# Unrolling the two layers in Python, carrying the last half-norm of a layer into the next feed-forward, and waiting per hidden chunk before the down projection

A Trainium2 kernel in raw Bass, reviewed for correctness before it was run.

## The reference

~~~python
import math
import jax, jax.numpy as jnp
from jax import lax
import numpy as np
D_MODEL = 1024
BATCH = 1
SEQ = 128
DEPTH = 2
DEC_BATCH = 1
DEC_SEQ = 512
PAST_LEN = 128
GRID_W = 64
HEAD_DIM = 64
NA_HEADS = 8
NA_WIDTH = NA_HEADS * HEAD_DIM
FNET_GROUPS = 4
FNET_GROUP_DIM = 128
FNET_WIDTH = FNET_GROUPS * FNET_GROUP_DIM
WIN_ROWS = 8
WIN_COLS = 16
D_FF = 2816
N_SUB = 3
N_MOD = 3 * N_SUB
IN_WIDTH = 3 * NA_WIDTH + FNET_WIDTH + 2 * D_MODEL
Q_BLOCK = 128
ATTN_SCALE = HEAD_DIM ** -0.5
ALPHA = (2 * DEPTH) ** 0.25
BETA = (8 * DEPTH) ** -0.25
LN_EPS = 1e-5
NEG_INF = -1e30
kernel_name = 'hybrid_fnet_natten_macaron_deepnorm_step'
def _layer_norm(x, g, b):
    xf = x.astype(jnp.float32)
    mu = jnp.mean(xf, axis=-1, keepdims=True)
    var = jnp.mean(jnp.square(xf - mu), axis=-1, keepdims=True)
    y = (xf - mu) * lax.rsqrt(var + LN_EPS)
    return (y * g.astype(jnp.float32) + b.astype(jnp.float32)).astype(x.dtype)
def _mods(cvec, w_ada, b_ada):
    m = jax.nn.silu(cvec) @ w_ada + b_ada
    return m.reshape(cvec.shape[0], 1, N_MOD, D_MODEL)
def _modulate(x, mods, i):
    return x * (1.0 + mods[:, :, 3 * i + 1]) + mods[:, :, 3 * i]
def _post_norm(x, y, mods, i, res_w, ln_g, ln_b):
    return _layer_norm(ALPHA * x + res_w * mods[:, :, 3 * i + 2] * y, ln_g[i], ln_b[i])
def _swiglu(u, w_up, w_down):
    a, g = jnp.split(u @ w_up, 2, axis=-1)
    return (jax.nn.silu(g) * a) @ w_down
def _ffn_sublayer(x, mods, i, w_up, w_down, ln_g, ln_b):
    y = _swiglu(_modulate(x, mods, i), w_up, w_down)
    return _post_norm(x, y, mods, i, 0.5, ln_g, ln_b)
def _heads(t):
    b_, l_ = t.shape[:2]
    return t.reshape(b_, l_, NA_HEADS, HEAD_DIM).transpose(0, 2, 1, 3)
def _merge_heads(o):
    b_, _, l_, _ = o.shape
    return o.transpose(0, 2, 1, 3).reshape(b_, l_, NA_WIDTH)
def _project_in(u, w_in):
    z = u @ w_in
    cuts = [NA_WIDTH, 2 * NA_WIDTH, 3 * NA_WIDTH, 3 * NA_WIDTH + FNET_WIDTH,
            3 * NA_WIDTH + FNET_WIDTH + D_MODEL]
    q, k, v, f, g_a, g_b = jnp.split(z, cuts, axis=-1)
    return _heads(q) * ATTN_SCALE, _heads(k), _heads(v), f, g_a, g_b
def _fourier_mix(f):
    b_, l_ = f.shape[:2]
    fg = f.reshape(b_, l_, FNET_GROUPS, FNET_GROUP_DIM).transpose(0, 2, 1, 3).astype(jnp.float32)
    y = jnp.fft.fft2(fg, norm='ortho').real
    return y.transpose(0, 2, 1, 3).reshape(b_, l_, FNET_WIDTH).astype(f.dtype)
def _merge_branches(f, o_na, g_a, g_b, w_fourier, w_na_out, w_out):
    branch_a = _fourier_mix(f) @ w_fourier
    branch_b = _merge_heads(o_na) @ w_na_out
    return (jax.nn.sigmoid(g_a) * branch_a + jax.nn.sigmoid(g_b) * branch_b) @ w_out
def _context_attention(q, k, v):
    b_, h_, lc, hd = q.shape
    nblk = lc // Q_BLOCK
    qb = q.reshape(b_, h_, nblk, Q_BLOCK, hd).transpose(2, 0, 1, 3, 4)
    def one_block(qi):
        s = jnp.einsum('bhqd,bhkd->bhqk', qi, k).astype(jnp.float32)
        p = jax.nn.softmax(s, axis=-1).astype(v.dtype)
        return jnp.einsum('bhqk,bhkd->bhqd', p, v)
    o = lax.map(one_block, qb)
    return o.transpose(1, 2, 0, 3, 4).reshape(b_, h_, lc, hd)
def _neighbourhood_attention(q, k, v, k_ctx, v_ctx, rpb):
    b_, h_, l_, hd = q.shape
    rows = l_ // GRID_W
    kr = min(WIN_ROWS, rows)
    qg = q.reshape(b_, h_, rows, GRID_W, hd)
    kg = k.reshape(b_, h_, rows, GRID_W, hd)
    vg = v.reshape(b_, h_, rows, GRID_W, hd)
    r_idx = jnp.arange(rows)
    r0 = jnp.clip(r_idx - kr // 2, 0, rows - kr)
    key_rows = r0[:, None] + jnp.arange(kr)[None, :]
    k_band = jnp.take(kg, key_rows, axis=2)
    v_band = jnp.take(vg, key_rows, axis=2)
    c_idx = jnp.arange(GRID_W)
    c0 = jnp.clip(c_idx - WIN_COLS // 2, 0, GRID_W - WIN_COLS)
    col_ok = (c_idx[None, :] >= c0[:, None]) & (c_idx[None, :] < c0[:, None] + WIN_COLS)
    dr = key_rows - r_idx[:, None] + (WIN_ROWS - 1)
    dc = jnp.clip(c_idx[None, :] - c_idx[:, None] + (WIN_COLS - 1), 0, 2 * WIN_COLS - 2)
    bias = rpb[:, dr[:, None, :, None], dc[None, :, None, :]].astype(jnp.float32)
    s_win = jnp.einsum('bhrqd,bhrkcd->bhrqkc', qg, k_band).astype(jnp.float32) + bias[None]
    s_win = jnp.where(col_ok[:, None, :], s_win, NEG_INF)
    s_ctx = jnp.einsum('bhrqd,bhjd->bhrqj', qg, k_ctx).astype(jnp.float32)
    n_win = kr * GRID_W
    s = jnp.concatenate([s_win.reshape(b_, h_, rows, GRID_W, n_win), s_ctx], axis=-1)
    p = jax.nn.softmax(s, axis=-1).astype(v.dtype)
    p_win = p[..., :n_win].reshape(b_, h_, rows, GRID_W, kr, GRID_W)
    p_ctx = p[..., n_win:]
    o = (jnp.einsum('bhrqkc,bhrkcd->bhrqd', p_win, v_band)
         + jnp.einsum('bhrqj,bhjd->bhrqd', p_ctx, v_ctx))
    return o.reshape(b_, h_, l_, hd)
def setup_inputs(seed: int = 0) -> dict:
    key = jax.random.key(seed)
    ks = jax.random.split(key, 20)
    nrm = lambda k_, shape, s: jax.random.normal(k_, shape, jnp.float32) * s
    return {
        'x_prompt': nrm(ks[0], (BATCH, SEQ, D_MODEL), 1.0),
        'x_sample': nrm(ks[1], (DEC_BATCH, DEC_SEQ, D_MODEL), 1.0),
        'cache_k': nrm(ks[2], (DEC_BATCH, DEPTH, NA_HEADS, PAST_LEN, HEAD_DIM), 1.0),
        'cache_v': nrm(ks[3], (DEC_BATCH, DEPTH, NA_HEADS, PAST_LEN, HEAD_DIM), 1.0),
        'c': nrm(ks[4], (DEC_BATCH, D_MODEL), 1.0),
        'c_ctx': nrm(ks[5], (D_MODEL,), 1.0),
        'w_ada': nrm(ks[6], (DEPTH, D_MODEL, N_MOD * D_MODEL), 0.5 * D_MODEL ** -0.5),
        'b_ada': nrm(ks[7], (DEPTH, N_MOD * D_MODEL), 0.01),
        'ln_g': 1.0 + nrm(ks[8], (DEPTH, N_SUB, D_MODEL), 0.01),
        'ln_b': nrm(ks[9], (DEPTH, N_SUB, D_MODEL), 0.01),
        'w_ff1_up': nrm(ks[10], (DEPTH, D_MODEL, 2 * D_FF), D_MODEL ** -0.5),
        'w_ff1_down': nrm(ks[11], (DEPTH, D_FF, D_MODEL), BETA * D_FF ** -0.5),
        'w_in': nrm(ks[12], (DEPTH, D_MODEL, IN_WIDTH), D_MODEL ** -0.5),
        'rpb': nrm(ks[13], (DEPTH, NA_HEADS, 2 * WIN_ROWS - 1, 2 * WIN_COLS - 1), 0.02),
        'w_fourier': nrm(ks[14], (DEPTH, FNET_WIDTH, D_MODEL), BETA * FNET_WIDTH ** -0.5),
        'w_na_out': nrm(ks[15], (DEPTH, NA_WIDTH, D_MODEL), BETA * NA_WIDTH ** -0.5),
        'w_out': nrm(ks[16], (DEPTH, D_MODEL, D_MODEL), BETA * D_MODEL ** -0.5),
        'w_ff2_up': nrm(ks[17], (DEPTH, D_MODEL, 2 * D_FF), D_MODEL ** -0.5),
        'w_ff2_down': nrm(ks[18], (DEPTH, D_FF, D_MODEL), BETA * D_FF ** -0.5),
    }
def reference(x_prompt, x_sample, cache_k, cache_v, c, c_ctx, w_ada, b_ada, ln_g, ln_b,
              w_ff1_up, w_ff1_down, w_in, rpb, w_fourier, w_na_out, w_out, w_ff2_up, w_ff2_down):
    y_p = x_prompt
    y_s = x_sample
    k_list, v_list = [], []
    for l in range(DEPTH):
        m_ctx = _mods(c_ctx[None, :], w_ada[l], b_ada[l])
        m_lat = _mods(c, w_ada[l], b_ada[l])
        y_p = _ffn_sublayer(y_p, m_ctx, 0, w_ff1_up[l], w_ff1_down[l], ln_g[l], ln_b[l])
        q, k, v, f, g_a, g_b = _project_in(_modulate(y_p, m_ctx, 1), w_in[l])
        o = _context_attention(q, k, v)
        mix = _merge_branches(f, o, g_a, g_b, w_fourier[l], w_na_out[l], w_out[l])
        y_p = _post_norm(y_p, mix, m_ctx, 1, 1.0, ln_g[l], ln_b[l])
        y_p = _ffn_sublayer(y_p, m_ctx, 2, w_ff2_up[l], w_ff2_down[l], ln_g[l], ln_b[l])
        k_list.append(k)
        v_list.append(v)
        y_s = _ffn_sublayer(y_s, m_lat, 0, w_ff1_up[l], w_ff1_down[l], ln_g[l], ln_b[l])
        q, k, v, f, g_a, g_b = _project_in(_modulate(y_s, m_lat, 1), w_in[l])
        o = _neighbourhood_attention(q, k, v, cache_k[:, l], cache_v[:, l], rpb[l])
        mix = _merge_branches(f, o, g_a, g_b, w_fourier[l], w_na_out[l], w_out[l])
        y_s = _post_norm(y_s, mix, m_lat, 1, 1.0, ln_g[l], ln_b[l])
        y_s = _ffn_sublayer(y_s, m_lat, 2, w_ff2_up[l], w_ff2_down[l], ln_g[l], ln_b[l])
    new_k = jnp.stack(k_list, axis=1)
    new_v = jnp.stack(v_list, axis=1)
    return (y_p, y_s, new_k, new_v)
_drawn_inputs = setup_inputs
def setup_inputs(seed=0):
    import zlib
    import numpy as np
    out = dict(_drawn_inputs(seed))
    spreads = {}
    factors = {'cache_k': 8.0, 'cache_v': 8.0, 'b_ada': 4.264, 'rpb': 8.0, 'w_na_out': 3.68}
    for name, (base, spread) in spreads.items():
        noise = np.random.default_rng([zlib.crc32(name.encode()), seed]).standard_normal(out[name].shape)
        drawn = base * np.exp(spread * noise) if base else spread * noise
        out[name] = __import__('jax').numpy.asarray(drawn.astype(out[name].dtype))
    for name, factor in factors.items():
        out[name] = (out[name] * factor).astype(out[name].dtype)
    return out
~~~

## The kernel before

This version passed the check below.

Parts that the change does not touch are left out, as marked.

~~~python
import numpy as np
from contextlib import ExitStack
import concourse.bass as bass
import concourse.mybir as mybir
F32 = mybir.dt.float32
F32R = mybir.dt.float32r
BF16 = mybir.dt.bfloat16
ALU = mybir.AluOpType
ACT = mybir.ActivationFunctionType
AX_X = mybir.AxisListType.X
P = 128
D = 1024
KD = D // P
DEPTH = 2
LAT, CTX = 512, 128
T = LAT + CTX
HT = T // 2
FF = 2816
HEADS, HD = 8, 64
NA = HEADS * HD
GRID_W, ROWS = 64, LAT // 64
WIN = 16
ATTN_SCALE = HD ** -0.5
ALPHA = (2 * DEPTH) ** 0.25
LN_EPS = 1e-5
NEG = -1e30
GROUPS = (8, 8, 6)
QTILE = 16
QB = GRID_W // QTILE
WCOLS = 32
KEY0 = (0, 8, 24, 32)
VTILES = ((0, 1), (4, 5), (5, 6), (2, 3))
BIAS_KIND = (0, 1, 1, 2)
BIAS_OFF = (16, 8, 0)
TW = 48
RW = 64
SEGS = (((0, HT, 0),), ((HT, LAT, 0), (LAT, T, 1)))
ADA_SUB = 3 * KD
TILES = 102
USES = 264
FIRST_ADA = 2 * KD
class Count:
    def __init__(self, sem, per_layer, first=0):
        self.sem, self.per_layer, self.first = sem, per_layer, first
        self.base, self.n = first, 0
    def at(self, back=0):
        return self.base + (self.n - back)
    def next(self, k=1):
        self.n += k
        return self.at()
def over(eng, trips, steps, body, met):
    met()
    kept = [(c, c.base, c.n) for c, _ in steps]
    with eng.Fori(0, trips) as i:
        for c, s in steps:
            c.base, c.n = eng.snap(c.at() + i * s), 0
        body(i)
        for c, s in steps:
            assert c.n == s, (c.sem, c.n, s)
    for (c, base, n), (_, s) in zip(kept, steps):
        c.base, c.n = base, n + trips * s
def over_layers(eng, counts, body):
    with eng.Fori(0, DEPTH) as layer:
        for c in counts:
            c.base, c.n = eng.snap(layer * c.per_layer + c.first), 0
        body(layer)
        for c in counts:
            assert c.n == c.per_layer, (c.sem, c.n, c.per_layer)
    for c in counts:
        c.base, c.n = c.first + DEPTH * c.per_layer, 0
def build(nc, a):
    ctx = ExitStack()
    with ctx:
        def sb(name, shape, dt=F32):
            return ctx.enter_context(nc.sbuf_tensor(name, shape, dt))
        def sem(name):
            return ctx.enter_context(nc.semaphore(name))
        X = sb("X", [P, KD, T])
        Uh = sb("Uh", [P, KD, T], F32R)
# ... lines 80 to 123 left out
        V = at("V", 32768, [P, 9, 256])
        G = at("G", 41984, [P, 4, ROWS, TW])
# ... lines 126 to 128 left out
        PT = at("PT", 58880, [P, 3, 384])
# ... lines 130 to 147 left out
        psum = ctx.enter_context(nc.psum_tensor("psum", [P, 8, 512], F32))
# ... lines 149 to 194 left out
        def pe_met():
            nc.tensor.sem_inc(s_stands["pe"], 1)
        def act_met():
            nc.scalar.sem_inc(s_stands["act"], 1)
        def dve_met():
# ... lines 200 to 212 left out
        def _(sp):
            for q in range(4):
                n = FIRST_ADA // 4
                sp.dma_start(ada0[:, q * n:(q + 1) * n, :],
                             a["ada"][q * n:(q + 1) * n].rearrange("c p k -> p c k")).then_inc(s_ada0[q], 16)
            for k in range(KD):
                sp.dma_start(X[:, k, :], a["xT"][k]).then_inc(s_x, 16)
            sp.dma_start(cst[:, :, :], a["dft_small"]).then_inc(s_cst, 16)
            sp.dma_start(ident[:, :], a["eye"]).then_inc(s_cst, 16)
            sp.dma_start(lng[:, :], a["lng"]).then_inc(s_cst, 16)
            sp.dma_start(lnb[:, :], a["lnb"]).then_inc(s_cst, 16)
            for s in range(2):
                sp.dma_start(w_raw[:, s, :, :], a["wstream"][s]).then_inc(s_wload[s], 16)
# ... lines 226 to 229 left out
            with sp.Fori(1, DEPTH * TILES // 2) as j:
                for s in range(2):
                    sp.wait_ge(s_wsplit, j * 2 + (s - 1))
                    sp.dma_start(w_raw[:, s, :, :], a["wstream"][j * 2 + s]).then_inc(s_wload[s], 16)
            sp.wait_ge(s_y, DEPTH * PER_LAYER["y"])
            for k in range(KD):
                sp.dma_start(a["yT"][k], X[:, k, :]).then_inc(s_out, 16)
# ... lines 237 to 250 left out
        def _(pe):
            C = make("tile use full h u mean sum sqsum var att p pt ptc o mix mrg".split(), u=0)
            tile, use = C["tile"], C["use"]
            slot = [0]
            def products(out, left, right, first, last):
                (lh, ll), (rh, rl) = left, right
                pe.matmul(out, lh, rh, start=first, stop=False)
# ... lines 258 to 277 left out
            use_no = [0]
            def next_use():
                pe.wait_ge(s_free, use.at(3))
                use.next()
                use_no[0] += 1
                return use_no[0] - 1
            def all_evacuated():
                pe.wait_ge(s_free, use.at())
            def filled(mm):
                mm.then_inc(s_full, 1)
                C["full"].next()
            def stationary(tiles, outs, moving, nk):
                for k in range(nk):
                    wh, wl = tiles.block()
                    wh, wl = wh[:, 0, :], wl[:, 0, :]
                    for i, (out, mv) in enumerate(zip(outs, moving)):
                        rh, rl = mv(k)
                        m1 = pe.matmul(out, wh, rh, start=(k == 0), stop=False)
                        tiles.started(m1)
                        pe.matmul(out, wh, rl, start=False, stop=False)
                        mm = pe.matmul(out, wl, rh, start=False, stop=(k == nk - 1))
                return mm
            def half(th, tl, h):
                return lambda k: (th[:, k, h * HT:(h + 1) * HT], tl[:, k, h * HT:(h + 1) * HT])
            def mean_of(u):
                pe.wait_ge(s_sum, C["sum"].next())
                h = halves["sum"]
                pe.matmul(bank(u, 0, 0, HT), ones[:, :], halves["mem"][3][:, h, :], start=True,
                          stop=True).then_inc(s_mean, 1)
                C["mean"].next()
            def variance_of(u):
                pe.wait_ge(s_sqsum, C["sqsum"].next())
                h = halves["sum"]
                pe.matmul(bank(u, 1, 0, HT), ones[:, :], halves["mem"][4][:, h, :], start=True,
                          stop=True).then_inc(s_var, 1)
                C["var"].next()
                halves["sum"] = 1 - h
            halves = {"sum": 0, "mem": None}
            def down_halves(nk, mh, ml, mem):
                halves["mem"] = mem
                for h in range(2):
                    tiles = Tiles()
                    if h == 1:
                        un = next_use()
                    mv = half(mh, ml, h)
                    for pair in range(KD // 2):
                        u = next_use()
                        for b in range(2):
                            mm = stationary(tiles, [bank(u, b, 0, HT)], [mv], nk)
                            if h == 1 and (pair, b) == (0, 0):
                                mean_of(un)
                            if h == 1 and (pair, b) == (2, 0):
                                variance_of(un)
                        filled(mm)
            def down(nk, mh, ml, n0, n1, tiles):
                for n in range(n0, n1):
                    u = next_use()
                    mm = stationary(tiles, [bank(u, h, 0, HT) for h in range(2)],
                                    [half(mh, ml, h) for h in range(2)], nk)
                    filled(mm)
            def pairs(trips, tiles_per, uses_per, body, extra=()):
                assert tiles_per % 2 == 0 and uses_per % 4 == 0
                start = use_no[0]
                over(pe, trips, [(tile, tiles_per), (use, uses_per), (C["full"], uses_per)]
                     + list(extra), body, pe_met)
                use_no[0] = start + uses_per * trips
            def u_ready(h, k):
                pe.wait_ge(s_u, C["u"].at() + (h * KD + k + 1))
            def first_up(pending):
                tiles = Tiles()
                un = next_use() if pending else None
                pairs_ = []
                for m in range(2):
                    pairs_.append(tiles.block(16))
                    u = next_use()
                    for b in range(2):
                        for k in range(KD):
                            if m == 0 and b == 0:
                                u_ready(0, k)
                            wh, wl = [w[:, b * KD + k, :] for w in pairs_[m]]
# ... lines 358 to 387 left out
            def ffn(pending):
                first_up(pending)
                for group, size in enumerate(GROUPS):
                    def up(i):
                        tiles = Tiles()
                        for m in range(2):
                            pair = tiles.block(16)
                            for h in range(2):
                                u = next_use()
                                for b in range(2):
                                    for k in range(KD):
                                        wh, wl = [w[:, b * KD + k, :] for w in pair]
                                        rh, rl = half(Uh, Ul, h)(k)
                                        out = bank(u, b, 0, HT)
                                        m1 = pe.matmul(out, wh, rh, start=(k == 0), stop=False)
                                        tiles.started(m1)
                                        pe.matmul(out, wh, rl, start=False, stop=False)
                                        mm = pe.matmul(out, wl, rh, start=False, stop=(k == KD - 1))
                                filled(mm)
                    pairs(size // 2 - (group == 0), 2, 4, up)
                    pe.wait_ge(s_h, C["h"].next(2 * size))
                    if group < 2:
                        pairs(2, 2, 4, lambda i: down(8, Hh, Hl, 0, 4, Tiles()))
                down_halves(size, Hh, Hl, norm_mem["f"])
            def attention():
                units = [(h, j) for h in range(4) for j in range(QB)] + [(h, QB) for h in range(4)]
                u0 = use_no[0]
                n = len(units)
                for i in range(n + 3):
                    if i < n:
                        h, j = units[i]
                        u = next_use()
                        po, hp = HD * (h % 2), h // 2
                        if j < QB:
                            q = qT[po:po + HD, hp, j * P:(j + 1) * P]
                            pe.matmul(bank(u, 0, 0, 256), q,
                                      kT[po:po + HD, hp, KEY0[j] * ROWS:KEY0[j] * ROWS + 256],
                                      start=True, stop=True)
                            mm = pe.matmul(bank(u, 1, 384, 512), q,
                                           ckT[po:po + HD, 2 * att_half[0] + hp, :], start=True, stop=True)
                        else:
                            mm = pe.matmul(bank(u, 0, 0, P), qT[po:po + HD, hp, LAT:T],
                                           kT[po:po + HD, hp, LAT:T], start=True, stop=True)
                        filled(mm)
                    if 2 <= i < n + 2:
# ... lines 433 to 466 left out
            def fourier():
# ... lines 468 to 499 left out
                filled(products(out, (cst_h[:, 1, :], cst_l[:, 1, :]), (CXh[:, :, P:256], CXl[:, :, P:256]),
                                False, True))
            def mixing():
                tiles = Tiles()
                un = next_use()
# ... lines 505 to 536 left out
                for hh in range(2):
# ... lines 538 to 545 left out
                    all_evacuated()
                    pe.wait_ge(s_att, C["att"].next(64 if hh == 0 else 32))
                    attention()
                token_major()
                token_major()
                fourier()
                def gates(i):
                    tiles = Tiles()
                    for pair in range(2):
# ... lines 555 to 569 left out
                        for m in range(2):
                            for h in range(2):
                                u = next_use()
                                for b, src in enumerate(((Yh, Yl), (Oh, Ol))):
                                    for k in range(4):
                                        wh, wl = [w[:, m * 8 + b * 4 + k, :] for w in blk]
                                        rh, rl = half(*src, h)(k)
                                        out = bank(u, b, 0, HT)
                                        m1 = pe.matmul(out, wh, rh, start=(k == 0), stop=False)
                                        tiles.started(m1)
                                        pe.matmul(out, wh, rl, start=False, stop=False)
                                        mm = pe.matmul(out, wl, rh, start=False, stop=(k == 3))
                                filled(mm)
                pe.wait_ge(s_mix, C["mix"].next())
                pairs(2, 6, 16, gates)
                pe.wait_ge(s_mrg, C["mrg"].next())
                down_halves(KD, Mh, Ml, norm_mem["m"])
            def layer(l):
                use_no[0] = 0
                ffn(False)
                mixing()
                ffn(True)
                un = next_use()
                mean_of(un)
                variance_of(un)
                assert slot[0] == 0 and use_no[0] == USES
            pe.sem_inc(s_wstart, 1)
            pe.wait_ge(s_init, 3)
            pe.wait_ge(s_cst, 64)
            over_layers(pe, list(C.values()), layer)
        @block.scalar
        def _(act):
            C = make("use full func mods u32 u xc sq added var std xn y att max cc exp pt ptc o ada kv".split())
            use = C["use"]
            def load_ada(chunk, s):
                act.dma_start(ada_w[:, s, :], a["ada"][chunk]).then_inc(s_aload[s], 16)
            def ada_pair():
                for s in (1, 0):
                    c = act.snap(C["ada"].at())
                    act.wait_ge(s_adone, c)
                    load_ada(c + FIRST_ADA, s)
                    C["ada"].next()
            def squares(h):
                for k in range(KD):
                    act.wait_ge(s_xc, C["xc"].next())
                    if k >= 4:
                        act.wait_ge(s_added, C["added"].next())
                    act.activation(sq[:, k % 4, :], X[:, k, h * HT:(h + 1) * HT], ACT.Square).then_inc(s_sq, 1)
                    C["sq"].next()
                C["added"].next(2)
            def deviation(u, h):
                act.wait_ge(s_var, C["var"].next())
                act.activation(std[:, h, :], bank(u, 1, 0, HT), ACT.Sqrt, bias=epsc[:, 0:1]).then_inc(s_std, 1)
                C["std"].next()
                use.next()
                use_no[0] += 1
            def finish(l, s, h):
                for k in range(KD):
                    act.wait_ge(s_xn, C["xn"].next())
                    act.wait_ge(s_u, C["u"].at() + (h * KD + k - 3))
                    for lo, hi, v in SEGS[h]:
                        i = act.activation(u32[:, k % 4, lo - h * HT:hi - h * HT], X[:, k, lo:hi], ACT.Identity,
                                           bias=lnm[:, v, 1, k:k + 1], scale=lnm[:, v, 0, k:k + 1])
                    i.then_inc(s_u32, 1)
                    C["u32"].next()
                    act.wait_ge(s_u32, C["u32"].at())
                    act_met()
                    col = act.snap(l * (3 * KD) + (s * KD + k))
                    act.activation(X[:, k, h * HT:(h + 1) * HT], X[:, k, h * HT:(h + 1) * HT], ACT.Identity,
                                   bias=lnb[:, bass.ds(col, 1)], scale=lng[:, bass.ds(col, 1)]).then_inc(s_y, 1)
                    C["y"].next()
                if h == 1:
                    C["u"].next(2 * KD)
            def norm(l, s, h, mem):
                nonlocal std, u32, sq
                std, u32, sq = mem[:3]
                u = use_no[0]
                squares(h)
                deviation(u, h)
                if h == 0:
                    act.wait_ge(s_mods, C["mods"].next())
                finish(l, s, h)
            def last_products(l, s, mem):
                skip(KD // 2)
                norm(l, s, 0, mem)
                skip(KD // 2)
            std = u32 = sq = None
            use_no = [0]
            def skip(n):
                use.next(n)
                C["full"].next(n)
                use_no[0] += n
            def ffn(l, s, pending):
                if pending:
                    norm(l, s - 1, 1, norm_mem["m"])
                for group, size in enumerate(GROUPS):
                    def up(i):
                        for _ in range(4):
                            u = use_no[0]
                            act.wait_ge(s_full, C["full"].next())
                            act.wait_ge(s_free, use.at(1))
                            act.activation(sg[:, u % 2, :], bank(u, 1, 0, HT), ACT.Silu).then_inc(s_func, 1)
                            C["func"].next()
                            use.next()
                            use_no[0] += 1
                        ada_pair()
                    if group == 0:
                        up(0)
                    start = use_no[0]
                    n = size // 2 - (group == 0)
                    over(act, n, [(use, 4), (C["full"], 4), (C["func"], 4), (C["ada"], 2)], up, act_met)
                    use_no[0] = start + 4 * n
                    if group < 2:
                        skip(KD)
                ada_pair()
                last_products(l, s, norm_mem["f"])
            def attention(hh):
                units = [(h, j) for h in range(4) for j in range(QB)] + [(h, QB) for h in range(4)]
                u0, n = use_no[0], len(units)
                for i in range(n + 2):
                    if i < n:
# ... lines 691 to 696 left out
                        w = 384 if j < QB else P
                        act.wait_ge(s_max, C["max"].next())
                        act.activation(pr[:, i % 3, 0:w], pr[:, i % 3, 0:w], ACT.Exp, bias=stat[:, i % 4, 1:2],
                                       accum_out=stat[:, i % 4, 2:3]).then_inc(s_exp, 1)
# ... lines 701 to 711 left out
                use_no[0] += n
            def mixing(l):
                norm(l, 0, 1, norm_mem["f"])
                for hh in range(2):
# ... lines 716 to 745 left out
                def gates(i):
                    for pair in range(2):
# ... lines 748 to 757 left out
                                use_no[0] += 1
                        skip(4)
                        for _ in range(1 + pair):
                            ada_pair()
                start = use_no[0]
                over(act, 2, [(use, 16), (C["full"], 16), (C["func"], 8), (C["ada"], 6)], gates, act_met)
                use_no[0] = start + 32
                over(act, 2, [(C["ada"], 2)], lambda i: ada_pair(), act_met)
                last_products(l, 1, norm_mem["m"])
            def layer(l):
                use_no[0] = 0
                ffn(l, 0, False)
                mixing(l)
                ffn(l, 2, True)
                norm(l, 2, 1, norm_mem["f"])
            act.dma_start(craw[:, 0, :], a["c"].partition_broadcast(P)).then_inc(s_csilu, 16)
            act.dma_start(craw[:, 1, :], a["c_ctx"].partition_broadcast(P)).then_inc(s_csilu, 16)
            act.dma_start(bada[:, :], a["bada"]).then_inc(s_csilu, 16)
            load_ada(FIRST_ADA, 0)
            act.wait_ge(s_csilu, 48)
            act.activation(csilu[:, :, :], craw[:, :, :], ACT.Silu).then_inc(s_csilu, 16)
            act.wait_ge(s_mods, 1)
            act.wait_ge(s_x, 16 * KD)
            for h in range(2):
                for k in range(KD):
                    if h * KD + k >= 4:
                        act.wait_ge(s_u, h * KD + k - 3)
                    for lo, hi, v in SEGS[h]:
                        i = act.activation(norm_mem["f"][1][:, k % 4, lo - h * HT:hi - h * HT], X[:, k, lo:hi],
                                           ACT.Identity, bias=mods[0][:, v, k:k + 1],
                                           scale=mods[0][:, v, KD + k:KD + k + 1])
                    i.then_inc(s_u32, 1)
            over_layers(act, list(C.values()), layer)
            act.wait_ge(s_kv, DEPTH * PER_LAYER["kv"])
            act.wait_ge(s_aload[0], (DEPTH * 3 * ADA_SUB // 2 + 1) * 16)
        @block.vector
        def _(dve):
            C = make("use full func h mods u32 u mean sum sq sqsum added std xc xn att kv max cc exp p pt o mix mrg ada dve".split())
            use = C["use"]
            use_no = [0]
            def link(i):
                i.then_inc(s_dve, 1)
# ... lines 800 to 803 left out
            def free(i):
                i.then_inc(s_free, 1)
                use.next()
                use_no[0] += 1
            def ada_pair(target, where, loaded, at=None):
                for s in range(2):
                    dve.wait_ge(s_aload[s], loaded)
# ... lines 811 to 815 left out
                    C["ada"].next()
                    dve.wait_ge(s_adone, C["ada"].at())
                link(dve.tensor_copy(target[:, :, bass.ds(where, 2)], acc4[:, :, :]))
            def finish_gate(m, q, weight):
# ... lines 820 to 822 left out
                if weight != 1.0:
                    link(dve.tensor_scalar(m[:, :, 2 * KD:], m[:, :, 2 * KD:], weight, None, ALU.mult))
            def finish_mods(m, q, ln=None):
                for v in range(2):
                    i = dve.tensor_tensor(m[:, v, 0:2 * KD], m[:, v, 0:2 * KD], bada[:, bass.ds(q, 2 * KD)], ALU.add)
# ... lines 828 to 838 left out
            def split_u(h, k, u32):
# ... lines 840 to 842 left out
                mark(dve.tensor_tensor(Ul[:, k, cols], u32[:, k % 4, :], Uh[:, k, cols].bitcast(F32),
                                       ALU.subtract), "u")
            def add_pair(m, h, pair, mem):
                u, total = use_no[0], mem[3][:, h, :]
                dve.wait_ge(s_full, C["full"].next())
# ... lines 848 to 858 left out
                else:
# ... lines 860 to 863 left out
                    else:
                        mark(i, "sum")
            def centre(h, mem):
                u, sq, total = use_no[0], mem[2], mem[4][:, h, :]
                dve.wait_ge(s_mean, C["mean"].next())
# ... lines 869 to 886 left out
                add(KD - 1)
            def normalise(h, mem, between=()):
                std, u32 = mem[:2]
                dve.wait_ge(s_std, C["std"].next())
# ... lines 891 to 898 left out
                for k in range(KD):
# ... lines 900 to 902 left out
                    if k in (2, 5, 7) and between:
                        between[(2, 5, 7).index(k)]()
            def last_products(l, s, mem, next_q):
                nxt = (s + 1) % 3
                dve.wait_ge(s_free, use.at())
# ... lines 908 to 912 left out
                add_pair(mods[s], 1, 3, mem)
            def pending_norm(mem):
                centre(1, mem)
                normalise(1, mem)
            def down(m, n_of, count):
                for n in range(count):
                    u = use_no[0]
                    dve.wait_ge(s_full, C["full"].next())
                    dve.wait_ge(s_free, use.at())
                    for h in range(2):
                        for lo, hi, v in SEGS[h]:
                            x = X[:, bass.ds(n_of(n), 1), lo:hi].rearrange("p a n -> p (a n)")
                            g = m[:, v, bass.ds(n_of(n) + 2 * KD, 1)]
                            i = dve.scalar_tensor_tensor(x, bank(u, h, lo - h * HT, hi - h * HT), g, x,
                                                         ALU.mult, ALU.add)
                    free(i)
            def down_loop(m):
                start = use_no[0]
                over(dve, 2, [(use, 4), (C["full"], 4)], lambda i: down(m, lambda n: i * 4 + n, 4),
                     dve_met)
                use_no[0] = start + KD
            def ffn(l, s, pending):
                nxt = (s + 1) % 3
                if pending:
                    pending_norm(norm_mem["m"])
                base = C["ada"].n
                chunk = 0
                for group, size in enumerate(GROUPS):
                    target, col = ((mods[s], 2 * KD), (mods[nxt], 0), (mods[nxt], KD))[group]
                    def evacuate(at, h):
                        u = use_no[0]
                        b = u % 2
                        dve.wait_ge(s_func, C["func"].next())
                        C["full"].next()
                        free(dve.tensor_tensor(hf[:, b, :], sg[:, b, :], bank(u, 0, 0, HT), ALU.mult))
                        dve.wait_ge(s_free, use.at())
                        hh, hl = [t[:, at, h * HT:(h + 1) * HT] for t in (Hh, Hl)]
                        if not isinstance(at, int):
                            hh, hl = [t.rearrange("p a n -> p (a n)") for t in (hh, hl)]
                        link(dve.tensor_copy(hh, hf[:, b, :]))
                        mark(dve.tensor_tensor(hl, hf[:, b, :], hh.bitcast(F32), ALU.subtract), "h")
                    if group == 0:
                        for h in range(2):
                            for m in range(2):
# ... lines 957 to 978 left out
            def attention(hh):
                units = [(h, j) for h in range(4) for j in range(QB)] + [(h, QB) for h in range(4)]
                u0, n = use_no[0], len(units)
                for i in range(n + 3):
# ... lines 983 to 1003 left out
                    if 1 <= i <= n:
                        b = i - 1
                        w = 384 if units[b][1] < QB else P
                        dve.wait_ge(s_exp, C["exp"].next())
                        link(dve.reciprocal(stat[:, b % 4, 3:4], stat[:, b % 4, 2:3]))
                        mark(dve.tensor_scalar(pr[:, b % 3, 0:w], pr[:, b % 3, 0:w], stat[:, b % 4, 3:4], None,
                                               ALU.mult), "p")
                    if 3 <= i:
                        h, j = units[i - 3]
                        po, chunk = HD * (h % 2), 2 * hh + h // 2
                        dve.wait_ge(s_o, C["o"].next())
                        free(dve.tensor_copy(o32[po:po + HD, chunk, j * P:(j + 1) * P],
                                             bank(u0 + i - 3, 0, 384, 512, po, po + HD)))
                C["pt"].next(3)
            def split_from(src, hi, lo):
                link(dve.tensor_copy(hi, src))
                return dve.tensor_tensor(lo, src, hi.bitcast(F32), ALU.subtract)
            def mixing(l):
                pending_norm(norm_mem["f"])
                base = C["ada"].n
                chunk = 0
                for hh in range(2):
                    for m in range(4):
                        u = use_no[0]
                        dve.wait_ge(s_full, C["full"].next())
                        dst = qT if m < 2 else kT
                        for h in range(2):
                            i = dve.tensor_scalar(dst[:, m % 2, h * HT:(h + 1) * HT], bank(u, h, 0, HT),
                                                  ATTN_SCALE if m < 2 else 1.0, None, ALU.mult)
                        free(i)
                    for t in range(5):
                        u = use_no[0]
                        dve.wait_ge(s_full, C["full"].next())
                        if t < 4:
                            dve.wait_ge(s_func, C["func"].next())
                        i = dve.tensor_copy(V[:, t if t < 4 else 7, :], bank(u, 0, 0, 256))
                        free(i)
                    for _ in range(2):
                        ada_pair(mods[1], 2 * KD + chunk, loads(l, base + chunk, 0))
                        chunk += 2
                    dve.wait_ge(s_att, C["att"].next(64 if hh == 0 else 32))
                    attention(hh)
                    dve.wait_ge(s_kv, C["kv"].next(32))
# ... lines 1047 to 1077 left out
                def gates(i):
                    for pair in range(2):
# ... lines 1080 to 1086 left out
                        for m in range(2):
                            for h in range(2):
# ... lines 1089 to 1095 left out
                                link(dve.tensor_tensor(dst.rearrange("p a n -> p (a n)"), ta[:, 0, :], ta[:, 1, :],
                                                       ALU.add))
                        if pair == 0:
                            ada_pair(mods[2], i * 6, loads(l, base + chunk, i * 3))
                        else:
                            for e in (2, 4):
                                ada_pair(mods[2], i * 6 + e, loads(l, base + chunk + e, i * 3))
                start = use_no[0]
                over(dve, 2, [(use, 16), (C["full"], 16), (C["func"], 8), (C["ada"], 6), (C["dve"], 8 + 9)], gates,
                     dve_met)
                use_no[0] = start + 32
                chunk += 12
                link(dve.tensor_copy(Mh[:, :, :], M32[:, :, :]))
                mark(dve.tensor_tensor(Ml[:, :, :], M32[:, :, :], Mh[:, :, :].bitcast(F32), ALU.subtract), "mrg")
                dve.wait_ge(s_mrg, C["mrg"].at())
                over(dve, 2, [(C["ada"], 2), (C["dve"], 3)],
                     lambda i: ada_pair(mods[2], i * 2 + 12, loads(l, base + chunk, i)), dve_met)
                finish_gate(mods[1], l * (3 * ADA_SUB) + (ADA_SUB + 2 * KD), 1.0)
                last_products(l, 1, norm_mem["m"], l * (3 * ADA_SUB) + 2 * ADA_SUB)
            def layer(l):
                use_no[0] = 0
                ffn(l, 0, False)
                mixing(l)
                ffn(l, 2, True)
                pending_norm(norm_mem["f"])
            for c in C.values():
                c.base, c.n = 0, 0
            dve.memset(epsc[:, :], LN_EPS)
            dve.memset(ones[:, :], 1.0 / D).then_inc(s_init, 1)
            dve.wait_ge(s_cst, 64)
            dve.tensor_copy(cst_h[:, :, :], cst[:, :, :]).then_inc(s_init, 1)
            dve.wait_ge(s_init, 2)
            dve.tensor_tensor(cst_l[:, :, :], cst[:, :, :], cst_h[:, :, :].bitcast(F32), ALU.subtract)\
                .then_inc(s_init, 1)
# ... lines 1130 to 1145 left out
            for h in range(2):
                for k in range(KD):
                    split_u(h, k, norm_mem["f"][1])
            dve.tensor_copy(lng0[:, :], lng[:, :])
            dve.tensor_copy(lnb0[:, :], lnb[:, :])
            link(dve.tensor_scalar(X[:, :, :], X[:, :, :], ALPHA, None, ALU.mult))
            n = (DEPTH * 3 - 1) * KD
            dve.tensor_scalar(lng[:, 0:n], lng[:, 0:n], ALPHA, None, ALU.mult)
            link(dve.tensor_scalar(lnb[:, 0:n], lnb[:, 0:n], ALPHA, None, ALU.mult))
            assert C["dve"].n == FIRST_DVE, C["dve"].n
            over_layers(dve, list(C.values()), layer)
NORMS = 3 * 2 * KD
UNITS = HEADS * (QB + 1)
PER_LAYER = dict(
    tile=TILES, use=USES, full=USES - 6, func=112, h=88, mods=3, u32=NORMS, u=NORMS, mean=6, sum=6, sqsum=6,
    added=6 * (KD - 2), var=6, std=6, xc=NORMS, sq=NORMS,
    xn=NORMS, y=NORMS, att=96, max=UNITS, cc=UNITS - HEADS, exp=UNITS, p=UNITS, pt=UNITS, ptc=UNITS, o=UNITS,
    mix=1, mrg=1, kv=64, ada=3 * ADA_SUB, dve=465)
FIRST_DVE = 36
def block(w, k, m):
    return w[k * P:(k + 1) * P, m * P:(m + 1) * P]
def weight_stream(w):
    deg = 2 * np.pi / LAT
    tok = (np.arange(LAT) % ROWS) * GRID_W + np.arange(LAT) // ROWS
    ang = deg * ((tok[:, None] * tok[None, :]) % LAT)
    waves = [(f(ang) / np.sqrt(LAT * P)).astype(np.float32).reshape(4, P, LAT).transpose(1, 0, 2).reshape(P, 16, P)
             for f in (np.cos, np.sin)]
    tiles = []
    def blocks(bs):
        for i in range(0, len(bs), 16):
            tiles.append(np.stack(bs[i:i + 16], axis=1))
    def ffn(up, dn):
        first = 0
        for size in GROUPS:
# ... lines 1180 to 1218 left out
OUTS = {"yT": (KD, P, T), "new_k": (2 * DEPTH, P, 2, P), "new_v": (2 * DEPTH, P, 256)}
# ... lines 1220 to 1238 left out
def program(nc, arrays):
    a = {n: nc.dram_tensor("in_" + n, v.shape, F32, kind="ExternalInput").ap() for n, v in arrays.items()}
    for n, shape in OUTS.items():
        a[n] = nc.dram_tensor(n, shape, F32, kind="ExternalOutput").ap()
    a["gath"] = nc.dram_tensor("gath", (DEPTH * HEADS, P, ROWS, TW), F32, kind="Internal").ap()
# ... lines 1244 to 1263 left out
~~~

## The change

The hardware loop over the two layers becomes a Python loop, so counters, LayerNorm columns and DRAM indices outside the inner loops become constants. The second-half norm at the end of layer 0 is moved into the start of layer 1's first feed-forward, so TensorE can start the next up projection on half 0 while that norm finishes. The down projection no longer waits for the whole hidden group. It waits chunk by chunk on `s_h`, so its first matmuls overlap the last evacuations.

~~~diff
--- before.py
+++ after.py
@@ -58,17 +58,11 @@
         for c, s in steps:
             assert c.n == s, (c.sem, c.n, s)
     for (c, base, n), (_, s) in zip(kept, steps):
         c.base, c.n = base, n + trips * s
-def over_layers(eng, counts, body):
-    with eng.Fori(0, DEPTH) as layer:
-        for c in counts:
-            c.base, c.n = eng.snap(layer * c.per_layer + c.first), 0
-        body(layer)
-        for c in counts:
-            assert c.n == c.per_layer, (c.sem, c.n, c.per_layer)
+def check_counts(counts):
     for c in counts:
-        c.base, c.n = c.first + DEPTH * c.per_layer, 0
+        assert c.at() == c.first + DEPTH * c.per_layer, (c.sem, c.at(), c.first, c.per_layer)
 def build(nc, a):
     ctx = ExitStack()
     with ctx:
         def sb(name, shape, dt=F32):
@@ -285,10 +279,12 @@
                 pe.wait_ge(s_free, use.at())
             def filled(mm):
                 mm.then_inc(s_full, 1)
                 C["full"].next()
-            def stationary(tiles, outs, moving, nk):
+            def stationary(tiles, outs, moving, nk, ready=None):
                 for k in range(nk):
+                    if ready is not None:
+                        ready(k)
                     wh, wl = tiles.block()
                     wh, wl = wh[:, 0, :], wl[:, 0, :]
                     for i, (out, mv) in enumerate(zip(outs, moving)):
                         rh, rl = mv(k)
@@ -312,9 +308,9 @@
                           stop=True).then_inc(s_var, 1)
                 C["var"].next()
                 halves["sum"] = 1 - h
             halves = {"sum": 0, "mem": None}
-            def down_halves(nk, mh, ml, mem):
+            def down_halves(nk, mh, ml, mem, ready=None):
                 halves["mem"] = mem
                 for h in range(2):
                     tiles = Tiles()
                     if h == 1:
@@ -322,19 +318,20 @@
                     mv = half(mh, ml, h)
                     for pair in range(KD // 2):
                         u = next_use()
                         for b in range(2):
-                            mm = stationary(tiles, [bank(u, b, 0, HT)], [mv], nk)
+                            first = (h, pair, b) == (0, 0, 0)
+                            mm = stationary(tiles, [bank(u, b, 0, HT)], [mv], nk, ready if first else None)
                             if h == 1 and (pair, b) == (0, 0):
                                 mean_of(un)
                             if h == 1 and (pair, b) == (2, 0):
                                 variance_of(un)
                         filled(mm)
-            def down(nk, mh, ml, n0, n1, tiles):
+            def down(nk, mh, ml, n0, n1, tiles, ready=None):
                 for n in range(n0, n1):
                     u = next_use()
                     mm = stationary(tiles, [bank(u, h, 0, HT) for h in range(2)],
-                                    [half(mh, ml, h) for h in range(2)], nk)
+                                    [half(mh, ml, h) for h in range(2)], nk, ready if n == n0 else None)
                     filled(mm)
             def pairs(trips, tiles_per, uses_per, body, extra=()):
                 assert tiles_per % 2 == 0 and uses_per % 4 == 0
                 start = use_no[0]
@@ -404,12 +401,15 @@
                                         pe.matmul(out, wh, rl, start=False, stop=False)
                                         mm = pe.matmul(out, wl, rh, start=False, stop=(k == KD - 1))
                                 filled(mm)
                     pairs(size // 2 - (group == 0), 2, 4, up)
-                    pe.wait_ge(s_h, C["h"].next(2 * size))
+                    made = C["h"].at()
+                    C["h"].next(2 * size)
+                    def hidden_ready(k):
+                        pe.wait_ge(s_h, made + max(4 if group == 0 else 2, 2 * (k + 1)))
                     if group < 2:
-                        pairs(2, 2, 4, lambda i: down(8, Hh, Hl, 0, 4, Tiles()))
-                down_halves(size, Hh, Hl, norm_mem["f"])
+                        pairs(2, 2, 4, lambda i: down(8, Hh, Hl, 0, 4, Tiles(), hidden_ready))
+                down_halves(size, Hh, Hl, norm_mem["f"], hidden_ready)
             def attention():
                 units = [(h, j) for h in range(4) for j in range(QB)] + [(h, QB) for h in range(4)]
                 u0 = use_no[0]
                 n = len(units)
@@ -583,30 +583,31 @@
                 pe.wait_ge(s_mix, C["mix"].next())
                 pairs(2, 6, 16, gates)
                 pe.wait_ge(s_mrg, C["mrg"].next())
                 down_halves(KD, Mh, Ml, norm_mem["m"])
-            def layer(l):
-                use_no[0] = 0
-                ffn(False)
-                mixing()
-                ffn(True)
-                un = next_use()
-                mean_of(un)
-                variance_of(un)
-                assert slot[0] == 0 and use_no[0] == USES
             pe.sem_inc(s_wstart, 1)
             pe.wait_ge(s_init, 3)
             pe.wait_ge(s_cst, 64)
-            over_layers(pe, list(C.values()), layer)
+            for l in range(DEPTH):
+                ffn(l > 0)
+                mixing()
+                ffn(True)
+            un = next_use()
+            mean_of(un)
+            variance_of(un)
+            assert slot[0] == 0 and use_no[0] == DEPTH * USES
+            check_counts(C.values())
         @block.scalar
         def _(act):
             C = make("use full func mods u32 u xc sq added var std xn y att max cc exp pt ptc o ada kv".split())
             use = C["use"]
             def load_ada(chunk, s):
                 act.dma_start(ada_w[:, s, :], a["ada"][chunk]).then_inc(s_aload[s], 16)
             def ada_pair():
                 for s in (1, 0):
-                    c = act.snap(C["ada"].at())
+                    c = C["ada"].at()
+                    if not isinstance(c, int):
+                        c = act.snap(c)
                     act.wait_ge(s_adone, c)
                     load_ada(c + FIRST_ADA, s)
                     C["ada"].next()
             def squares(h):
@@ -632,12 +633,11 @@
                                            bias=lnm[:, v, 1, k:k + 1], scale=lnm[:, v, 0, k:k + 1])
                     i.then_inc(s_u32, 1)
                     C["u32"].next()
                     act.wait_ge(s_u32, C["u32"].at())
-                    act_met()
-                    col = act.snap(l * (3 * KD) + (s * KD + k))
+                    col = l * (3 * KD) + (s * KD + k)
                     act.activation(X[:, k, h * HT:(h + 1) * HT], X[:, k, h * HT:(h + 1) * HT], ACT.Identity,
-                                   bias=lnb[:, bass.ds(col, 1)], scale=lng[:, bass.ds(col, 1)]).then_inc(s_y, 1)
+                                   bias=lnb[:, col:col + 1], scale=lng[:, col:col + 1]).then_inc(s_y, 1)
                     C["y"].next()
                 if h == 1:
                     C["u"].next(2 * KD)
             def norm(l, s, h, mem):
@@ -658,11 +658,13 @@
             def skip(n):
                 use.next(n)
                 C["full"].next(n)
                 use_no[0] += n
-            def ffn(l, s, pending):
-                if pending:
+            def ffn(l, s):
+                if s:
                     norm(l, s - 1, 1, norm_mem["m"])
+                elif l:
+                    norm(l - 1, 2, 1, norm_mem["f"])
                 for group, size in enumerate(GROUPS):
                     def up(i):
                         for _ in range(4):
                             u = use_no[0]
@@ -763,14 +765,8 @@
                 over(act, 2, [(use, 16), (C["full"], 16), (C["func"], 8), (C["ada"], 6)], gates, act_met)
                 use_no[0] = start + 32
                 over(act, 2, [(C["ada"], 2)], lambda i: ada_pair(), act_met)
                 last_products(l, 1, norm_mem["m"])
-            def layer(l):
-                use_no[0] = 0
-                ffn(l, 0, False)
-                mixing(l)
-                ffn(l, 2, True)
-                norm(l, 2, 1, norm_mem["f"])
             act.dma_start(craw[:, 0, :], a["c"].partition_broadcast(P)).then_inc(s_csilu, 16)
             act.dma_start(craw[:, 1, :], a["c_ctx"].partition_broadcast(P)).then_inc(s_csilu, 16)
             act.dma_start(bada[:, :], a["bada"]).then_inc(s_csilu, 16)
             load_ada(FIRST_ADA, 0)
@@ -786,9 +782,14 @@
                         i = act.activation(norm_mem["f"][1][:, k % 4, lo - h * HT:hi - h * HT], X[:, k, lo:hi],
                                            ACT.Identity, bias=mods[0][:, v, k:k + 1],
                                            scale=mods[0][:, v, KD + k:KD + k + 1])
                     i.then_inc(s_u32, 1)
-            over_layers(act, list(C.values()), layer)
+            for l in range(DEPTH):
+                ffn(l, 0)
+                mixing(l)
+                ffn(l, 2)
+            norm(DEPTH - 1, 2, 1, norm_mem["f"])
+            check_counts(C.values())
             act.wait_ge(s_kv, DEPTH * PER_LAYER["kv"])
             act.wait_ge(s_aload[0], (DEPTH * 3 * ADA_SUB // 2 + 1) * 16)
         @block.vector
         def _(dve):
@@ -930,13 +931,15 @@
                 start = use_no[0]
                 over(dve, 2, [(use, 4), (C["full"], 4)], lambda i: down(m, lambda n: i * 4 + n, 4),
                      dve_met)
                 use_no[0] = start + KD
-            def ffn(l, s, pending):
+            def ffn(l, s):
                 nxt = (s + 1) % 3
-                if pending:
+                if s:
                     pending_norm(norm_mem["m"])
-                base = C["ada"].n
+                elif l:
+                    pending_norm(norm_mem["f"])
+                base = C["ada"].n - l * (3 * ADA_SUB)
                 chunk = 0
                 for group, size in enumerate(GROUPS):
                     target, col = ((mods[s], 2 * KD), (mods[nxt], 0), (mods[nxt], KD))[group]
                     def evacuate(at, h):
@@ -1019,9 +1022,9 @@
                 link(dve.tensor_copy(hi, src))
                 return dve.tensor_tensor(lo, src, hi.bitcast(F32), ALU.subtract)
             def mixing(l):
                 pending_norm(norm_mem["f"])
-                base = C["ada"].n
+                base = C["ada"].n - l * (3 * ADA_SUB)
                 chunk = 0
                 for hh in range(2):
                     for m in range(4):
                         u = use_no[0]
@@ -1111,14 +1114,8 @@
                 over(dve, 2, [(C["ada"], 2), (C["dve"], 3)],
                      lambda i: ada_pair(mods[2], i * 2 + 12, loads(l, base + chunk, i)), dve_met)
                 finish_gate(mods[1], l * (3 * ADA_SUB) + (ADA_SUB + 2 * KD), 1.0)
                 last_products(l, 1, norm_mem["m"], l * (3 * ADA_SUB) + 2 * ADA_SUB)
-            def layer(l):
-                use_no[0] = 0
-                ffn(l, 0, False)
-                mixing(l)
-                ffn(l, 2, True)
-                pending_norm(norm_mem["f"])
             for c in C.values():
                 c.base, c.n = 0, 0
             dve.memset(epsc[:, :], LN_EPS)
             dve.memset(ones[:, :], 1.0 / D).then_inc(s_init, 1)
@@ -1152,9 +1149,16 @@
             n = (DEPTH * 3 - 1) * KD
             dve.tensor_scalar(lng[:, 0:n], lng[:, 0:n], ALPHA, None, ALU.mult)
             link(dve.tensor_scalar(lnb[:, 0:n], lnb[:, 0:n], ALPHA, None, ALU.mult))
             assert C["dve"].n == FIRST_DVE, C["dve"].n
-            over_layers(dve, list(C.values()), layer)
+            for c in C.values():
+                c.base, c.n = c.first, 0
+            for l in range(DEPTH):
+                ffn(l, 0)
+                mixing(l)
+                ffn(l, 2)
+            pending_norm(norm_mem["f"])
+            check_counts(C.values())
 NORMS = 3 * 2 * KD
 UNITS = HEADS * (QB + 1)
 PER_LAYER = dict(
     tile=TILES, use=USES, full=USES - 6, func=112, h=88, mods=3, u32=NORMS, u=NORMS, mean=6, sum=6, sqsum=6,
~~~

## The check

The check is the build for the chip, then a run in the instruction-level simulator with its race detector on. The run must end, and the outputs must be finite and agree with the reference within bounds. The ways it can end:

A. it passes
B. a data race: two accesses to the same memory (SBUF, PSUM or DRAM) that nothing orders, a PSUM bank conflict among them
C. a semaphore race: a wait that different increments can meet, or an increment or clear that is not ordered with a wait and can change what the wait sees
D. deadlock or hang: instructions wait on each other for ever, whether the build finds the cycle, the simulator stops, or the run times out
E. NaN or inf turns up in an output or on the way
F. wrong values: finite, but they differ from the reference by more than the check allows
G. a read of memory that was never written or still holds another tile's data, or an access out of bounds
H. the build refuses the kernel: no space, an operand or instruction that the hardware rules do not allow, or a check of the builder such as low-precision accumulation
I. the chip stops the program with an error

## The review, before the run

**Per-chunk wait on the hidden state.** VectorE writes `Hh`/`Hl` and marks `s_h` on the `hl` subtract, after `link` on the `hh` copy. TensorE reads both.
- In group 0 the first four marks come `for h in range(2): for m in range(2)`, that is (m0,h0), (m1,h0), (m0,h1), (m1,h1). Chunk 0 is complete after three marks and chunk 1 after four.
- `max(4 if group == 0 else 2, 2 * (k + 1))` gives 4, 4, 6, 8 and so on, up to 16. TensorE's later `up` order is m then h, so chunk k is complete at 2(k+1).
- Groups 1 and 2 need 2, 4, … up to 16 and 12, which matches `C["h"].next(2 * size)`. The layer total is 2·(8+8+6)·2 = 88.
- `down` repeats the waits in trip 2 with the same constant `made`, where they are already met. `down_halves` waits in its first `stationary` only, and that call covers every k and both halves.
- The first `filled(mm)` of any down therefore still follows all marks of the group. Later consumers keep every ordering they had.

**Hidden buffer reuse.** The next group's evacuation follows `s_func`, which follows `s_full` from an up matmul issued after the whole previous down. This is unchanged.

**PSUM.** An early down still passes `pe.wait_ge(s_free, use.at(3))`, so use u−4 is freed before its two banks are written. The free is VectorE's multiply after ScalarE's SiLU. Stalling inside an accumulation group is harmless, since no other group writes that bank meanwhile.

**Deadlock.** The missing `s_h` marks depend only on up products already issued and on ada loads. None depends on the down, so no cycle arises.

**Layer boundary.** ScalarE and VectorE keep their old order: the norm of sublayer 2, half 1, then the next ffn. Only TensorE is reordered.
- `first_up(True)` takes `un` as its first use, so use numbers are unchanged: 263 + 264 + 1 = 528.
- It reads `Uh` half 0 behind `u_ready` while half 1 is being written in other columns.
- `halves["mem"]` is still `norm_mem["f"]`, and `halves["sum"]` is 1 as required.
- Means total 5 + 6 + 1 = 12 = 2·6.
- ScalarE has waited on `s_var` and VectorE on `s_mean` and `s_std` before either touches the next layer's scratch.

**State no longer reset per layer.** `use_no` runs on, but 264 is a multiple of 4. Bank slots and `sg` parity agree with the old reset. `slot` stays aligned because 102 tiles is even.

**Ada indices.** `over` leaves `base` alone and adds to `n`, so `C["ada"].n - l * (3 * ADA_SUB)` is the position inside the layer that `loads` had before. VectorE sets `c.base = c.first` explicitly. `check_counts` compares the totals.

**Removed `act_met`.** It stood between a pending wait and a register snap. With `col` an integer, the `s_u32` wait precedes the in-place activation directly. The largest column is 24+16+7 = 47 of 48.

**Static values where registers were.** This area deserves the least trust. If `use.first` is 0, as seems likely, the first TensorE uses now emit `wait_ge(s_free, -3)`, then −2 and −1. ScalarE's first `use.at(1)` gives −1. text: Before, these waits took register values in layer 0, and whatever those were, they were accepted. Now they are immediates, and a builder that demands non-negative immediates would refuse them. `eng.snap(c.at() + i * s)` is now integer plus expression. `ada_pair` guards its snap against plain integers; omitted helpers might not. No shown line proves a refusal.

**Numerics.** The products and their accumulation order are unchanged.

A 0.69, B 0.07, C 0.04, D 0.04, E 0.01, F 0.03, G 0.02, H 0.09, I 0.01

Forecast: A

## The result

The version passed the check. It also gave the right result on a Trainium2 chip.

## An earlier try

An earlier version of this change deadlocked:

~~~text
DeadlockException: Deadlock detected!
simulate(): machine quiescent with 44 timeline(s) still parked — deadlock:
  core 0 I-13358: parked on SemWait { wait: SyncWait { sync_type: semaphore, id: 110, ant_name: Some("ada_chunk_done"), wait_mode: sem_ge_imm, wait_value: Some(74), wait_reg: None }, receive_overhead_ns: 4 }
  core 0 I-18159: parked on SemWait { wait: SyncWait { sync_type: semaphore, id: 108, ant_name: Some("ada_loaded0"), wait_mode: sem_ge_imm, wait_value: Some(1168), wait_reg: None }, receive_overhead_ns: 7 }
  core 0 I-18161: parked on DeviceAcquire { device: Engine { engine: DVE, component: WAIT_STAGE }, role: OTHER, parts: DeviceParts { mask: 65535, mode: 0 } }
  core 0 I-18163: parked on DeviceAcquire { device: Engine { engine: DVE, component: WAIT_STAGE }, role: OTHER, parts: DeviceParts { mask: 65535, mode: 0 } }
  core 0 I-21534: parked on SemWait { wait: SyncWait { sync_type: semaphore, id: 106, ant_name: Some("w_split"), wait_mode: sem_ge_reg, wait_value: None, wait_reg: Some("SP_tmp_249") }, receive_overhead_ns: 0 }
[cut]
~~~

From that version to this one:

~~~diff
--- before.py
+++ after.py
@@ -932,19 +932,19 @@
                 over(dve, 2, [(use, 4), (C["full"], 4)], lambda i: down(m, lambda n: i * 4 + n, 4),
                      dve_met)
                 use_no[0] = start + KD
             def ffn(l, s):
                 nxt = (s + 1) % 3
                 if s:
                     pending_norm(norm_mem["m"])
                 elif l:
                     pending_norm(norm_mem["f"])
-                base = C["ada"].n
+                base = C["ada"].n - l * (3 * ADA_SUB)
                 chunk = 0
                 for group, size in enumerate(GROUPS):
                     target, col = ((mods[s], 2 * KD), (mods[nxt], 0), (mods[nxt], KD))[group]
                     def evacuate(at, h):
                         u = use_no[0]
                         b = u % 2
                         dve.wait_ge(s_func, C["func"].next())
                         C["full"].next()
                         free(dve.tensor_tensor(hf[:, b, :], sg[:, b, :], bank(u, 0, 0, HT), ALU.mult))
@@ -1017,19 +1017,19 @@
                         dve.wait_ge(s_o, C["o"].next())
                         free(dve.tensor_copy(o32[po:po + HD, chunk, j * P:(j + 1) * P],
                                              bank(u0 + i - 3, 0, 384, 512, po, po + HD)))
                 C["pt"].next(3)
             def split_from(src, hi, lo):
                 link(dve.tensor_copy(hi, src))
                 return dve.tensor_tensor(lo, src, hi.bitcast(F32), ALU.subtract)
             def mixing(l):
                 pending_norm(norm_mem["f"])
-                base = C["ada"].n
+                base = C["ada"].n - l * (3 * ADA_SUB)
                 chunk = 0
                 for hh in range(2):
                     for m in range(4):
                         u = use_no[0]
                         dve.wait_ge(s_full, C["full"].next())
                         dst = qT if m < 2 else kT
                         for h in range(2):
                             i = dve.tensor_scalar(dst[:, m % 2, h * HT:(h + 1) * HT], bank(u, h, 0, HT),
                                                   ATTN_SCALE if m < 2 else 1.0, None, ALU.mult)
~~~

## Why

**The wait that an earlier try got wrong.** VectorE's `ada_pair` waits `dve.wait_ge(s_aload[s], loaded)` with a value from `loads(l, base + chunk, …)`. In the old kernel `over_layers` set `c.n` to 0 at each layer, so `base = C["ada"].n` was a position inside the layer, and `loads` took the layer as a separate argument. With the Python loop `n` runs on. `over` restores `base` and adds to `n`, so `n` is 72 (3 · 24) when layer 1 begins. The earlier try kept `base = C["ada"].n` and so counted layer 0 twice.

The numbers fit. Slot 0 gets one load before the layers and one per `ada_pair`. A layer has 36 pairs (12 in each feed-forward, 12 in mixing), so 37 · 16 = 592 had arrived by the end of layer 0. An extra 72 chunks is 36 loads per slot, or 576, and 592 + 576 = 1168, the value at which I-18159 is parked. It is also the kernel's final total, `(DEPTH * 3 * ADA_SUB // 2 + 1) * 16`.

In code order, VectorE stood at the `s_aload[0]` wait of its first pair of layer 1, before the increment of `s_adone` that the pair brings. ScalarE stood in its own `ada_pair` at `act.wait_ge(s_adone, c)` with 74, before the `load_ada` behind that wait. The value is an immediate, which fits the straight-line `up(0)` of layer 1. VectorE waited for loads that ScalarE would issue only after VectorE's next chunk. The next slot-0 load would have given only 608. The other visible waiters, such as the `w_split` wait, look like followers.

`C["ada"].n - l * (3 * ADA_SUB)` restores the position in both `ffn` and `mixing`. The version with those two lines passes, so they decide the matter. A base that is too small would give a wait that can be met early, and VectorE could read `ada_w` during a load (not run).

**Hidden chunks.** `max(4 if group == 0 else 2, 2 * (k + 1))` follows the order of VectorE's marks. In group 0 the order `for h in range(2):` / `for m in range(2):` completes chunk 0 only at the third mark and chunk 1 at the fourth. A bare `2 * (k + 1)` would ask for only two marks at chunk 0, one fewer than its second half needs (not run). The last k waits for 16, or 12 in group 2. So the first `filled(mm)` of a down projection, and all that hangs on it, still follows every mark of the group.

**PSUM reuse.** The old group-wide wait also meant that the up products had been evacuated. What remains is `pe.wait_ge(s_free, use.at(3))`, which requires use u−4 to be freed before its banks are written again.

**The layer boundary.** ScalarE and VectorE still run the last half-norm before the next feed-forward. TensorE takes `un` as the first use of `first_up(True)`, so the sequence of uses is unchanged: 263 + 264 + 1 = 528. Because 264 is a multiple of 4, dropping `use_no[0] = 0` moves no bank or `sg` parity, and because 102 is even the weight slot stays aligned. An odd use total would have shifted the `sg` parity.

**Not settled.** The body of `loads` is left out, so its formula is inferred from the parked value. Whether the first `use.at(3)` is negative is also open, since the start value of `use` is not printed. The pass shows only that the emitted wait was accepted. No run isolates the per-chunk waits.

## On a chip

The simulator pass with its race detector does not by itself show how accesses overlap in time on silicon; the Trainium skill's page "PSUM — Partial Sum Buffer" says that two engines on one bank and quadrant at once raise an error, that colliding reads mostly return wrong data and that colliding writes are mostly dropped. This version also gave the right result on a Trainium2 chip, but how many runs that covers is not shown.

## The review in hindsight

The forecast was right. The steps that decided it were the mark order in group 0, giving 4, 4, 6, 8, and the remark that `over` "leaves `base` alone and adds to `n`", so that the corrected expression is the position inside the layer. That remark is the one the earlier deadlock confirms.

The flaw is the ranking. The review gave "the least trust" to possibly negative wait immediates and put 0.09 on a refused build; nothing was refused. The ada position got one short paragraph and no worked numbers, although its two `base` lines read a counter's `n`, which had changed meaning. Working out 592 for slot 0 at the start of layer 1 would have given it a number to check, although the body of `loads` was not printed. The review also let "`check_counts` compares the totals" stand as support. That check compares only end totals and cannot see a position derived from `n`: the earlier try got through the build and hung in the simulator.

## What to carry to other kernels

When a hardware loop is unrolled in Python, find every expression that reads a counter's offset directly and ask whether the loop used to reset it. If the layer is also passed as an argument, an offset that runs on can count it twice. Work out the wait value at the start of the second trip and compare it with the increments that can have happened by then. A check of final totals does not catch this; the earlier try passed the build and deadlocked in the second layer.
